# A change to a kernel

A Trainium2 kernel in Tile. Each change is traced through the code before it is run; then its result is given, and at the end why.

## The inputs

From the reference program:

~~~python
D_MODEL = 1024
BATCH = 1
SEQ = 1024
DEPTH = 2
HEAD_DIM = 64
N_MIXERS = 2
A_Q_HEADS = 16
A_KV_HEADS = 4
A_HALF_WINDOW = 128
B_GROUPS = ((128, 1), (512, 4), (2048, 16))
B_Q_HEADS = 8
B_KV_HEADS = 2
D_FF = -(-8 * D_MODEL // (3 * 256)) * 256
A_QKV = (A_Q_HEADS + 2 * A_KV_HEADS) * HEAD_DIM
B_QKV = len(B_GROUPS) * (B_Q_HEADS + 2 * B_KV_HEADS) * HEAD_DIM
A_OUT = A_Q_HEADS * HEAD_DIM
B_OUT = B_Q_HEADS * HEAD_DIM
N_A_LAYERS = (DEPTH + 1) // 2
N_B_LAYERS = DEPTH // 2
RMS_EPS = 1e-6
NEG = -1e30
kernel_name = "hybrid_window_dilated_alibi_encoder"
_drawn_inputs = setup_inputs
def setup_inputs(seed: int = 0) -> dict:
    key = jax.random.key(seed)
    ks = jax.random.split(key, 16)
    D = D_MODEL
    nrm = lambda k, shape, scale: jax.random.normal(k, shape, jnp.float32) * scale
    return {
        "x": nrm(ks[0], (BATCH, SEQ, D), 1.0),
        "c": nrm(ks[1], (BATCH, D), 1.0),
        "ada_w": nrm(ks[2], (DEPTH, D, 6 * D), 0.5 * D ** -0.5),
        "ada_b": nrm(ks[3], (DEPTH, 6 * D), 0.1),
        "norm_mix": 1.0 + nrm(ks[4], (DEPTH, D), 0.05),
        "norm_ffn": 1.0 + nrm(ks[5], (DEPTH, D), 0.05),
        "ffn_w_in": nrm(ks[6], (DEPTH, D, 2 * D_FF), D ** -0.5),
        "ffn_w_out": nrm(ks[7], (DEPTH, D_FF, D), D_FF ** -0.5),
        "a_w_in": nrm(ks[8], (N_A_LAYERS, D, A_QKV), D ** -0.5),
        "a_w_out": nrm(ks[9], (N_A_LAYERS, A_OUT, D), A_OUT ** -0.5),
        "a_sink": nrm(ks[10], (N_A_LAYERS, A_Q_HEADS), 0.5),
        "b_w_in": nrm(ks[11], (N_B_LAYERS, D, B_QKV), D ** -0.5),
        "b_w_out": nrm(ks[12], (N_B_LAYERS, B_OUT, D), B_OUT ** -0.5),
        "final_norm": 1.0 + nrm(ks[13], (D,), 0.05),
    }
def setup_inputs(seed=0):
    import zlib
    import numpy as np
    out = dict(_drawn_inputs(seed))
    spreads = {}
    factors = {'norm_mix': 5.23, 'a_sink': 64.0}
    for name, (base, spread) in spreads.items():
        noise = np.random.default_rng([zlib.crc32(name.encode()), seed]).standard_normal(out[name].shape)
        drawn = base * np.exp(spread * noise) if base else spread * noise
        out[name] = jnp.asarray(drawn.astype(out[name].dtype))
    for name, factor in factors.items():
        out[name] = (out[name] * factor).astype(out[name].dtype)
    return out
~~~

## The kernel

This version passes the check below. Parts that the changes do not touch are left out, as marked.

~~~python
from collections import deque
from contextlib import ExitStack
import concourse.bass as bass
import concourse.tile as tile
from concourse import mybir
F = mybir.dt.float32
R = mybir.dt.float32r
I32 = mybir.dt.int32
AF = mybir.ActivationFunctionType
ALU = mybir.AluOpType
AX = mybir.AxisListType
P = 128
D = 1024
KT = D // P
T = 1024
HT = 512
NF = 22
# ... lines 18 to 20 left out
SLOPE_A = [2.0 ** (-8.0 * k / 16) for k in range(1, 17)]
SLOPE_B = [2.0 ** (-8.0 * k / 24) for k in range(1, 25)]
# ... lines 23 to 25 left out
V_NM, V_NF, V_FN, V_C, V_AB = 0, 16, 32, 40, 48
V_W = 144
N_FIRST = 6
FIRST_D = ((0, 1), (1, 1), (2, 2), (4, 2), (6, 2))
def f32(ap):
    return ap.bitcast(F)
def halves(t):
    return slice(t * HT, (t + 1) * HT)
def head_rows(par):
    return slice(64 * par, 64 * par + 64), slice(64 - 64 * par, 128 - 64 * par)
class Trunk:
    def __init__(self, ctx, tc, a, out, layers=(0, 1)):
        self.tc, self.nc, self.a, self.out, self.layers = tc, tc.nc, a, out, layers
        self.ctx = ctx
        self.w_low = self.nc.gpsimd
        self.t2 = 3
        self.plan, self.ready = deque(), deque()
    def sb(self, name):
        return self.tc.tile_pool(name=name, bufs=1, reuse_waits="tile")
    def psum(self, name):
        return self.tc.tile_pool(name=name, bufs=1, space=bass.MemoryType.PSUM, reuse_waits="tile")
    def setup(self):
        nc, ctx, a = self.nc, self.ctx, self.a
# ... lines 49 to 54 stand in the diff
        self.vec = c.tile([P, V_W], F, name="vec")
        self.ones = c.tile([P, P], F, name="ones")
        self.cond = c.tile([P, KT], F, name="cond")
        self.mod = c.tile([P, 2, 48], F, name="mod")
        self.gain = c.tile([P, 2, 2, KT], F, name="gain")
        self.sink = c.tile([P, 2, 16], F, name="sink")
# ... lines 61 to 63 left out
        nc.scalar.activation(self.cond, self.vec[:, V_C:V_C + KT], AF.Silu)
# ... lines 65 to 69 left out
    def ada_columns(self, layer, acc, tr, pool, cols):
# ... lines 71 to 75 left out
        ps = self.psn.tile([P, HT], F, name="ps_n", tag="n")
# ... lines 77 to 79 left out
        bias = self.vec[:, V_AB + 48 * layer:V_AB + 48 * layer + 48]
# ... lines 81 to 85 left out
    def ada_steps(self, layer, chunks, pool, bufs=2):
        nc = self.nc
        for c in chunks:
            acc = pool.tile([P, D], F, name="ada_acc", tag="ada_acc", bufs=1)
            for k in range(KT):
                w = pool.tile([P, D], F, name="ada_w", tag="ada_w", bufs=bufs)
                nc.sync.dma_start(w, self.a["ada_w"][layer, k * P:(k + 1) * P, c * D:(c + 1) * D])
                s = self.cond[:, k:k + 1]
                if k == 0:
                    nc.vector.tensor_scalar(acc, w, s, None, op0=ALU.mult)
                else:
                    nc.vector.scalar_tensor_tensor(acc, w, s, acc, op0=ALU.mult, op1=ALU.add)
                yield
            tr = pool.tile([P, D], F, name="ada_t", tag="ada_w", bufs=bufs)
            self.ada_columns(layer, acc, tr, pool, slice(8 * c, 8 * c + 8))
            if c in (1, 4):
                self.ada_gain(layer, c // 3, 0, KT)
            yield
    def split_w(self, w, raw):
        self.nc.scalar.activation(w[:, 0], raw, AF.Copy)
        self.w_low.tensor_tensor(w[:, 1], raw, f32(w[:, 0]), op=ALU.subtract)
    def load_w(self, src, w):
        pool, n = self.raw[0]
        self.raw.rotate(1)
        raw = pool.tile([P, D], F, name="raw", tag="raw", bufs=n)
# ... lines 111 to 113 left out
    def fetch(self):
        key = self.plan.popleft()
        src = self.a[key[0]][key[1:]]
        self.ready.append((key, self.load_w(src, self.main.tile([P, 2, D], R, name="w", tag="w", bufs=2))))
# ... lines 118 to 123 left out
    def new_ssq(self, pool):
        return pool.tile([P, HT], F, name="ssq", tag="ssq", bufs=1)
    def square(self, x, k, ssq, pool):
        nc = self.nc
        if k == 0:
            nc.scalar.activation(ssq, x, AF.Square)
        else:
            sq = pool.tile([P, HT], F, name="sq", tag="t2", bufs=self.t2)
            nc.scalar.activation(sq, x, AF.Square)
            nc.vector.tensor_tensor(ssq, ssq, sq, op=ALU.add)
    def rms(self, ssq, pool):
        nc = self.nc
        ps = self.psn.tile([P, HT], F, name="ps_n", tag="n")
        for j in range(4):
            nc.tensor.matmul(ps[:, j:j + 1], lhsT=ssq[:, j * P:(j + 1) * P], rhs=self.ones[:, 0:1], start=True, stop=True)
        st = self.main.tile([P, 3, 4], F, name="st", tag="nst", bufs=2)
        v, y, t = st[:, 0], st[:, 1], st[:, 2]
        nc.scalar.activation(v, ps[:, 0:4], AF.Copy, bias=EPS, scale=1.0 / D)
        nc.gpsimd.tensor_scalar(y.bitcast(I32), v.bitcast(I32), -0.5, float(0x5F3759DF), op0=ALU.mult, op1=ALU.add)
        for _ in range(3):
            nc.gpsimd.tensor_tensor(t, y, y, op=ALU.mult)
            nc.gpsimd.tensor_tensor(t, t, v, op=ALU.mult)
            nc.gpsimd.tensor_scalar(t, t, -0.5, 1.5, op0=ALU.mult, op1=ALU.add)
            nc.gpsimd.tensor_tensor(y, y, t, op=ALU.mult)
        dg = pool.tile([P, HT], F, name="dg", tag="t2", bufs=self.t2)
        for j in range(4):
            nc.vector.tensor_scalar(dg[:, j * P:(j + 1) * P], self.ident, y[:, j:j + 1], None, op0=ALU.mult)
        rb = self.psn.tile([P, HT], F, name="ps_n", tag="n")
        nc.tensor.matmul(rb, lhsT=self.ones, rhs=dg, start=True, stop=True)
        return rb
    def htile(self, shape, dtype=R):
        return self.main.tile([P] + shape, dtype, name="h", tag="h", bufs=8)
    def modulate(self, x, k, rb, layer, j, pool, h):
        nc = self.nc
        sh = self.mod[:, layer, 24 * j + k:24 * j + k + 1]
        t = pool.tile([P, HT], F, name="ht", tag="t2", bufs=self.t2)
        nc.vector.scalar_tensor_tensor(t, x, self.gain[:, layer, j, k:k + 1], rb, op0=ALU.mult, op1=ALU.mult)
        nc.scalar.activation(h[0], t, AF.Identity, bias=sh)
        nc.vector.scalar_tensor_tensor(h[1], t, sh, f32(h[0]), op0=ALU.add, op1=ALU.subtract)
    def new_h(self):
        out = []
        for _ in range(KT // 2):
# ... lines 166 to 176 stand in the diff
        mm(ps, lhsT=w[0], rhs=x[0], start=first, stop=False)
        mm(ps, lhsT=w[0], rhs=x[1], start=False, stop=False)
        mm(ps, lhsT=w[1], rhs=x[0], start=False, stop=last)
    def project(self, ps, w, h, n=KT):
        wv = w.rearrange("p s (k f) -> p s k f", f=P)
# ... lines 182 to 209 stand in the diff
        act = self.act_tiles(f)[0]
        s = self.pool.tile([P, HT], F, name="silu", tag="t2", bufs=self.t2)
        nc.scalar.activation(s, gate, AF.Silu)
        u = self.pool.tile([P, HT], F, name="u", tag="t2", bufs=self.t2)
        nc.vector.tensor_tensor(u, s, up, op=ALU.mult)
        nc.scalar.activation(act[:, 0, halves(t)], u, AF.Copy)
        nc.vector.tensor_tensor(act[:, 1, halves(t)], u, f32(act[:, 0, halves(t)]), op=ALU.subtract)
    def up(self, f, ts=(0, 1)):
        pss = {}
        for gu in range(2):
            w = self.weight("ffn_w_in", self.layer, f, gu)
            for t in ts:
                pss[gu, t] = ps = self.bank()
                self.project(ps, w, self.hf[t])
                self.step()
        for t in ts:
            self.swiglu(f, t, pss[0, t], pss[1, t])
        if 1 in ts:
            self.load_w(self.a["ffn_w_out"][self.layer, f * P:(f + 1) * P, :], self.act_tiles(f)[1])
    def down(self, fs, finish=None):
        for t in range(2):
            ssq = self.new_ssq(self.pool) if finish else None
            for d in range(KT):
                dd = slice(d * P, (d + 1) * P)
                ps = self.bank()
                for f in fs:
                    act, wo = self.acts[f]
                    self.acc3(ps, (wo[:, 0, dd], wo[:, 1, dd]), (act[:, 0, halves(t)], act[:, 1, halves(t)]), f == fs[0], f == fs[-1])
                self.residual(self.xs[t][d], ps, self.layer, 5, d)
                if finish:
# ... lines 240 to 247 stand in the diff
        prev = None
        for blk in blocks:
            for i, f in enumerate(blk):
                self.up(f, (1,) if f < early else (0, 1))
# ... lines 252 to 255 left out
    def probs(self, psp, att, qs, kh, kl, rows, lo, hi, bias, sink, n, l, width, bufs):
        nc = self.nc
        pt = [att.tile([P, width], F, name="p", tag="p", bufs=bufs) for _ in range(4)]
        for g in range(4):
            ps = psp.tile([P, HT], F, name="ps_s", tag="s", bufs=2)
            nc.tensor.matmul(ps[:, lo:hi], lhsT=qs[g], rhs=kh, start=True, stop=False)
            nc.tensor.matmul(ps[:, lo:hi], lhsT=qs[g][rows], rhs=kl, start=False, stop=True)
# ... lines 263 to 277 stand in the diff
                nc.vector.tensor_scalar(pt[g][:, lo:hi], pt[g][:, lo:hi], r[:, g:g + 1], None, op0=ALU.mult)
            else:
                nc.scalar.activation(pt[g][:, lo:hi], pt[g][:, lo:hi], AF.Copy, scale=r[:, g:g + 1])
        return pt
    def weigh(self, psp, att, pt, chunks, out, low, par):
        nc = self.nc
        own, other = head_rows(par)
        po = psp.tile([P, HT], F, name="ps_o", tag="o", bufs=1)
        for i, (col, v) in enumerate(chunks):
            tp = psp.tile([P, HT], F, name="ps_t", tag="t", bufs=2)
            for g in range(4):
                nc.tensor.transpose(tp[:, g * P:(g + 1) * P], pt[g][:, col:col + P], self.ident)
            pp = att.tile([P, 2, HT], R, name="pp", tag="pp", bufs=3)
# ... lines 291 to 296 left out
        nc.vector.tensor_tensor(out, pv[other], low, op=ALU.add)
    def stack_q(self, ps, par, out, view=lambda ap: ap):
# ... lines 299 to 301 left out
        nc.vector.scalar_tensor_tensor(out[other], view(ps[own]), 0.125, f32(out[own]), op0=ALU.mult, op1=ALU.subtract)
    def bias_tiles(self, pool, dist, slopes, bufs):
        bs = []
        for s in slopes:
            b = pool.tile([P, 384], F, name="bias", tag="bias", bufs=bufs)
# ... lines 307 to 324 stand in the diff
        att = self.att = self.kqv.enter_context(self.sb("att_a"))
        self.kh = [att.tile([P, T], R, name=f"kh{i}") for i in range(4)]
        self.kl = [att.tile([P, T], R, name=f"kl{i}") for i in range(2)]
        self.vt = att.tile([P, 8, 4, P], R, name="vt")
        self.q = {}
# ... lines 330 to 337 stand in the diff
            xs = [[], []]
            def load_x(t, i):
                xs[t].append(self.htile([4, HT], F) if (t, i) == (1, 0) else st.tile([P, 4, HT], F, name="xs", tag="xs", bufs=2))
                nc.sync.dma_start(xs[t][i], a["x"][4 * i:4 * i + 4, :, halves(t)].rearrange("k p q -> p k q"))
            def tiles(t):
                return [xs[t][k // 4][:, k % 4] for k in range(KT)]
            for i in range(2):
                load_x(0, i)
            self.setup_late()
            ssq = self.new_ssq(st)
# ... lines 348 to 354 stand in the diff
            def load_ada(d0, n):
                ws = []
                for i in range(n):
                    w = self.htile([2 * D], F)
                    nc.sync.dma_start(w, a[f"ada_w0_{d0}"][:, 2 * i * D:2 * (i + 1) * D])
                    ws += [w[:, c:c + 2 * P * n] for c in range(0, 2 * D, 2 * P * n)]
                wss.append(ws)
            for c in FIRST_D[:2]:
                load_ada(*c)
            for ci, (d0, n) in enumerate(FIRST_D):
                ws = wss[ci]
# ... lines 366 to 382 left out
                for j in range(2):
                    c = slice(8 * j + d0, 8 * j + d0 + n)
                    nc.vector.tensor_tensor(self.mod[:, 0, c], pa[:, j * n:j * n + n], self.vec[:, V_AB:V_AB + 48][:, c], op=ALU.add)
                self.ada_gain(0, 0, d0, d0 + n)
                for d in range(d0, d0 + n):
                    raw = st.tile([P, N_FIRST * P], F, name="raw1", tag="raw1", bufs=3)
                    nc.sync.dma_start(raw, a["a_w_first"][d])
                    self.modulate(tiles(0)[d], d, rb, 0, 0, st, h[0][d])
                    wf = self.main.tile([P, 2, D], R, name="w", tag="w", bufs=2)[:, :, 0:N_FIRST * P]
                    self.split_w(wf, raw)
                    for i in range(N_FIRST):
                        c = slice(i * P, (i + 1) * P)
# ... lines 395 to 401 stand in the diff
            for i in range(2, N_FIRST):
                self.q_out_a((i - 2) // 4, (i - 2) % 4, 0, pss[i])
        return h
    def k_out_a(self, j, t, ps):
        nc = self.nc
        for par in range(2):
            own, other = head_rows(par)
            hd = self.kh[2 * j + par]
            nc.scalar.activation(hd[own, halves(t)], ps[own], AF.Copy)
            nc.scalar.activation(hd[other, halves(t)], ps[own], AF.Copy)
            nc.vector.tensor_tensor(self.kl[j][own, halves(t)], ps[own], f32(hd[own, halves(t)]), op=ALU.subtract)
    def q_out_a(self, p, g, t, ps):
        for par in range(2):
            o = self.att.tile([P, HT], R, name="q", tag="q", bufs=16)
            self.stack_q(ps, par, o)
            self.q[(p, g, par, t)] = o
    def layer_a(self, h, x_src):
        nc, a, sb = self.nc, self.a, self.sb
        self.t2 = 4
# ... lines 421 to 442 stand in the diff
            bg = self.ada_steps(0, (2, 3, 4), pre, 4)
            def step(n):
                for _ in range(n):
                    next(bg, None)
            for g in range(4):
                if 2 + 4 + g >= N_FIRST:
                    q_tile(1, g, 0)
                    step(2)
            w = pre.tile([P, 2, KT, 256], R, name="wv")
# ... lines 452 to 468 stand in the diff
            p, par, t = hd // 2, hd % 2, b // 4
            lo, hi = (0 if b > 0 else P), (384 if b < 7 else 256)
            k0 = (b - 1) * P
            own, _ = head_rows(par)
            c = slice((b % 4) * P, (b % 4) * P + P)
            ml = wk.tile([P, 2, 4], F, name="ml", tag="ml", bufs=6)
            return self.probs(psp, wk, [q[(p, g, par, t)][:, c] for g in range(4)], kh[hd][:, k0 + lo:k0 + hi], kl[p][own, k0 + lo:k0 + hi],
                              own, lo, hi, bias, [self.sink[:, s, 4 * hd:4 * hd + 4] for s in range(2)], ml[:, 0], ml[:, 1], 384, 11)
        def second(hd, b, pt, oT):
# ... lines 478 to 480 left out
            os = wk.tile([P, HT], F, name="os", tag="t2", bufs=self.t2)
            osv = os.rearrange("p (g q) -> p g q", q=P)
            self.weigh(psp, wk, pt, [(c * P, vt[:, b - 1 + c, hd]) for c in cs], osv[own], osv[other], par)
            osv = osv[own]
            c = slice((b % 4) * P, (b % 4) * P + P)
            nc.scalar.activation(oT[p][0][own, :, c], osv, AF.Copy)
# ... lines 487 to 496 stand in the diff
        units = [(t, hd, b) for t in range(2) for hd in range(4) for b in range(4 * t, 4 * t + 4)]
        pend = deque()
        done = 0
        for i, (t, hd, b) in enumerate(units):
            if i % 16 == 0:
                oTs.append([[self.htile([4, HT]) for _ in range(2)] for _ in range(2)])
            if b % 4 == 0:
                bias = self.bias_tiles(wk, dist, SLOPE_A[4 * hd:4 * hd + 4], 6)
            pend.append((hd, b, first(hd, b, bias), oTs[t]))
# ... lines 506 to 513 left out
        while fill:
            fill.popleft()()
# ... lines 516 to 524 stand in the diff
            out_proj(ps, d, oTs[1])
            x = self.xs[1][d]
# ... lines 527 to 535 stand in the diff
        dram = self.dram
        vd = dram.tile([T, 3, 2, P], F, name="vd")
        qd = dram.tile([3, 4, 2, P, T], F, name="qd")
        od = [None, dram.tile([P, 4, T], F, name="od1"), dram.tile([P, 4, T], F, name="od2")]
        sd = [[dram.tile([2, 64, 64], F, name=f"sd{t}_{i}") for i in range(3)] for t in range(2)]
        ad = [[dram.tile([8, HT], F, name=f"ad{t}_{i}") for i in range(3)] for t in range(2)]
# ... lines 542 to 559 stand in the diff
            off, n = DIST[gi]
            dist[gi] = kp.tile([P, n], F, name=f"dist{gi}")
# ... lines 562 to 567 left out
        def part(gi, t, ap):
            if gi == 0:
                return ap[:, halves(t)]
# ... lines 571 to 583 stand in the diff
                src = view(gi)(ps[own])
                nc.scalar.activation(part(gi, t, kh[par][own]), src, AF.Copy)
# ... lines 586 to 592 stand in the diff
            nc.scalar.activation(vs[:, :, 0:64], pv, AF.Copy)
# ... lines 594 to 625 stand in the diff
            v = wk.tile([P, 8, P], R, name="v", tag="v", bufs=3)
            src = vd[:, gi, kv]
            if gi == 0:
                nc.sync.dma_start(f32(v[:, 1:8]), src[64:T - 64].rearrange("(c p) d -> p c d", p=P))
                nc.sync.dma_start(f32(v[64:128, 0]), src[0:64])
                nc.sync.dma_start(f32(v[0:64, 0]), src[T - 64:T])
            elif gi == 1:
                for r in range(4):
                    nc.sync.dma_start(f32(v[:, 2 * r:2 * r + 2]), src.rearrange("(c p r) d -> r p c d", p=P, r=4)[r])
# ... lines 635 to 638 left out
        def first(gi, kv, u, q2, bias, v):
            own, _ = head_rows(kv)
            kh, kl = ks[gi]
            lo, hi, k0, bo = 0, 256, 0, 0
# ... lines 643 to 646 left out
            elif gi == 1:
                k0 = (u // 2) * 256
                bo = 0 if u % 2 else P
# ... lines 650 to 653 left out
            ml = wk.tile([P, 2, 4], F, name="ml", tag="ml", bufs=6)
            su = u if gi != 1 else u % 2 * 4 + u // 2
# ... lines 656 to 662 stand in the diff
                if lo:
                    nc.gpsimd.memset(pt[g][:, 0:lo], 0.0)
                if gi == 0 and hi < 256:
                    nc.gpsimd.memset(pt[g][:, hi:256], 0.0)
            return pt, chunks
        def second(gi, kv, u, pt, chunks):
            own, other = head_rows(kv)
            os = wk.tile([P, 4, P], F, name="os", tag="os", bufs=3)
# ... lines 671 to 675 left out
        def stat_out(gi, t):
            n = 64 if gi == 2 else 32
            so = wk.tile([64, 2, P], F, name="so", tag="so", bufs=1)
            for s in range(2):
                tp = psp.tile([P, HT], F, name="ps_t", tag="t", bufs=2)
                src = stats[gi][:, s].rearrange("p k g u -> p (k g) u")
                tq = tp[0:n, 0:P]
                dst = sd[t][gi][s]
# ... lines 684 to 699 left out
        def combine(t):
# ... lines 701 to 704 left out
            ml = wk.tile([64, 2, 3, 64], F, name="ml_all", tag="ml_all", bufs=1)
            for gi in range(3):
                nc.sync.dma_start(ml[:, :, gi], sd[t][gi].rearrange("s p j -> p s j"))
            wt = wk.tile([64, 3, 64], F, name="wt", tag="wt", bufs=1)
            top = wk.tile([64, 2, 64], F, name="top", tag="top", bufs=1)
            for s in range(2):
                nc.vector.tensor_copy(wt[:, 1].rearrange("p (i r) -> p i r", r=4), ml[:, s, 1].rearrange("p (r i) -> p i r", r=4))
                nc.vector.tensor_copy(wt[:, 2].rearrange("p (i u r) -> p i u r", u=8, r=2), ml[:, s, 2].rearrange("p (u r i) -> p i u r", u=8, r=2))
                nc.vector.tensor_copy(ml[:, s, 1:3], wt[:, 1:3])
            m, l = ml[:, 0], ml[:, 1]
            nc.vector.tensor_tensor(top[:, 0], m[:, 0], m[:, 1], op=ALU.min)
            nc.vector.tensor_tensor(top[:, 0], top[:, 0], m[:, 2], op=ALU.min)
# ... lines 717 to 725 stand in the diff
                nc.vector.tensor_tensor(wt[:, gi], wt[:, gi], top[:, 1], op=ALU.mult)
                nc.sync.dma_start(ad[t][gi].rearrange("h (c j) -> (h c) j", j=64), wt[:, gi])
                al.append(self.htile([4, HT], F))
                for kv in range(2):
                    nc.sync.dma_start(al[gi][64 * kv:64 * kv + 64], ad[t][gi][4 * kv:4 * kv + 4].unsqueeze(0).broadcast_to([64, 4, HT]))
            oT = [self.htile([4, HT]) for _ in range(2)]
            for g in range(4):
                s = wk.tile([P, HT], F, name="s", tag="t2", bufs=self.t2)
                w2 = wk.tile([P, HT], F, name="w2", tag="t2", bufs=self.t2)
                w3 = wk.tile([P, HT], F, name="w3", tag="t2", bufs=self.t2)
                nc.vector.tensor_tensor(w3.rearrange("p (i j r) -> p j r i", j=8, r=2), o3[:, g].rearrange("p (j r i) -> p j r i", r=2, i=32),
                                        al[2][:, g].rearrange("p (i j r) -> p j r i", j=8, r=2), op=ALU.mult)
                nc.vector.tensor_tensor(w2.rearrange("p (i r) -> p r i", r=4), o2[:, g].rearrange("p (r i) -> p r i", r=4),
                                        al[1][:, g].rearrange("p (i r) -> p r i", r=4), op=ALU.mult)
                nc.vector.tensor_tensor(s, o1[t][:, g], al[0][:, g], op=ALU.mult)
                nc.gpsimd.tensor_tensor(w2, w2, w3, op=ALU.add)
                nc.vector.tensor_tensor(s, s, w2, op=ALU.add)
                nc.scalar.activation(oT[0][:, g], s, AF.Copy)
                nc.vector.tensor_tensor(oT[1][:, g], s, f32(oT[0][:, g]), op=ALU.subtract)
            return [(oT[0][:, g], oT[1][:, g]) for g in range(4)]
        wcur = {}
        def out_proj(ps, d, oT):
# ... lines 748 to 757 stand in the diff
        for gi in (1, 0):
            fill.extend([lambda gi=gi, t=t: k_tile(gi, t) for t in range(2)])
            if gi:
                fill.extend([lambda gi=gi, g=g, t=t: q_tile(gi, g, t) for g in range(4) for t in range(2)])
            else:
                fill.extend([lambda gi=gi, g=g, t=t: q_tile(gi, g, t) for t in range(2) for g in range(4)])
        fill.extend([lambda d=d: out_0(d) for d in range(KT)])
        units = [(2, kv, u) for kv in range(2) for u in range(8)]
        units += [(1, kv, u) for kv in range(2) for u in range(8)]
# ... lines 767 to 777 left out
        for i, (gi, kv, u) in enumerate(units):
# ... lines 779 to 787 left out
            if u % (8 if gi else 4) == 0:
                bias = self.bias_tiles(wk, dist[gi], SLOPE_B[8 * gi + 4 * kv:8 * gi + 4 * kv + 4], 5)
# ... lines 790 to 796 stand in the diff
                done += 1
            if len(pend) > 2:
# ... lines 799 to 801 left out
        stat_out(0, 1)
        oTs[1] = combine(1)
# ... lines 804 to 811 stand in the diff
            out_proj(ps, d, oTs[1])
            x = self.xs[1][d]
# ... lines 814 to 822 stand in the diff
        if self.layers[0] == 0:
            h = self.start()
        else:
            h = self.start_plain()
        x_src = a["x"]
        for n, layer in enumerate(self.layers):
            self.w_low = nc.gpsimd
            early = (self.layer_a if layer == 0 else self.layer_b)(h, x_src)
            self.w_low = nc.vector
            last = n == len(self.layers) - 1
            h = []
            x_src = None if last else self.dram.tile([KT, P, T], F, name="xd")
            def finish(t, ssq):
                if last:
                    rb = self.rms(ssq, self.pool)
                    for k in range(KT):
                        y = self.pool.tile([P, HT], F, name="y", tag="t2", bufs=self.t2)
# ... lines 840 to 853 stand in the diff
            for _ in self.ada_steps(1, range(6), st):
                pass
            for t in range(2):
                ssq = self.new_ssq(st)
                xs = [st.tile([P, HT], F, name=f"xs{t}_{k}") for k in range(KT)]
                for k in range(KT):
                    nc.sync.dma_start(xs[k], a["x"][k, :, halves(t)])
                    self.square(xs[k], k, ssq, st)
                h.append(self.norm_half(xs, ssq, 1, 0, st))
# ... lines 863 to 927 left out
~~~

## The check

Each version is built for the chip and then run in the instruction-level simulator with its race detector on. The run must end, and the outputs must be finite and agree with the reference within bounds. A version can fail by a data race, a semaphore race, a deadlock, NaN or inf, wrong values, a read of memory that it has not written, or a refusal by the build. The simulator fills memory that was never written with NaN and refuses most reads of bytes that still belong to an earlier tile. Tile gives a tile its slot at its first write; tiles of one tag take their slots in the order in which the code first writes them, while other ready work may be reordered; a deadlock over slots is found when the kernel is built.

## Change 1, to the kernel above

~~~diff
--- before.py
+++ after.py
@@ -49,6 +49,7 @@
         self.const = ctx.enter_context(self.sb("const"))
         self.main = ctx.enter_context(self.sb("main"))
         self.psn = ctx.enter_context(self.psum("psn"))
+        self.banks = deque([(self.psn, 2)])
         self.dram = ctx.enter_context(self.tc.tile_pool(name="dram", bufs=1, space=bass.MemoryType.DRAM))
         c = self.const
         self.cst = c.tile([P, C_W], F, name="cst")
@@ -166,11 +167,12 @@
             h = self.htile([2, 2, HT])
             out += [(h[:, 0, 0], h[:, 0, 1]), (h[:, 1, 0], h[:, 1, 1])]
         return out
-    def norm_half(self, xs, ssq, layer, j, pool):
+    def norm_half(self, xs, ssq, layer, j, pool, later=0):
         rb = self.rms(ssq, pool)
         h = self.new_h()
-        for k in range(KT):
-            self.modulate(xs[k], k, rb, layer, j, pool, h[k])
+        with self.tc.high_priority(offset=-later):
+            for k in range(KT):
+                self.modulate(xs[k], k, rb, layer, j, pool, h[k])
         return h
     def acc3(self, ps, w, x, first, last):
         mm = self.nc.tensor.matmul
@@ -182,28 +184,32 @@
         for k in range(n):
             self.acc3(ps, (wv[:, 0, k], wv[:, 1, k]), h[k], k == 0, k == n - 1)
     def project_rows(self, ps, w, h, c):
+        ws = [(v[:, 0, k], v[:, 1, k]) for v in w for k in range(v.shape[2])]
         for k in range(KT):
-            self.acc3(ps, (h[k][0][:, c], h[k][1][:, c]), (w[:, 0, k], w[:, 1, k]), k == 0, k == KT - 1)
+            self.acc3(ps, (h[k][0][:, c], h[k][1][:, c]), ws[k], k == 0, k == KT - 1)
     def residual(self, x, ps, layer, c, d):
         self.nc.vector.scalar_tensor_tensor(x, ps, self.mod[:, layer, c * 8 + d:c * 8 + d + 1], x, op0=ALU.mult, op1=ALU.add)
     def ffn_begin(self, layer, name):
         self.layer = layer
         self.fes = ExitStack()
-        self.pool = self.fes.enter_context(self.sb("ffn_" + name))
+        px0, self.pact, self.paux, self.pool, px1 = (self.fes.enter_context(self.sb(n + name)) for n in ("x0_", "act_", "aux_", "ffn_", "x1_"))
         self.psf = self.fes.enter_context(self.psum("psf_" + name))
-        self.raw = deque([(self.pool, 2)])
-        self.xs = [[self.pool.tile([P, HT], F, name=f"x{t}_{k}") for k in range(KT)] for t in range(2)]
+        self.raw = deque([(self.main, 1), (self.paux, 1)])
+        self.banks = deque([(self.psn, 2)] * 2 + [(self.psf, 5)] * 5)
+        self.xs = [[pool.tile([P, HT], F, name=f"x{t}_{k}") for k in range(KT)] for t, pool in enumerate((px0, px1))]
         self.hf = [None, None]
         self.acts = {}
         self.bg = None
     def bank(self):
-        return self.psf.tile([P, HT], F, name="ps_d", tag="d", bufs=7)
+        pool, n = self.banks[0]
+        self.banks.rotate(-1)
+        return pool.tile([P, HT], F, name="ps_d", tag="d", bufs=n)
     def step(self):
         if self.bg is not None:
             next(self.bg, None)
     def act_tiles(self, f):
         if f not in self.acts:
-            self.acts[f] = (self.pool.tile([P, 2, T], R, name="act", tag="act", bufs=3), self.pool.tile([P, 2, D], R, name="wo", tag="wo", bufs=3))
+            self.acts[f] = (self.pact.tile([P, 2, T], R, name="act", tag="act", bufs=3), self.pact.tile([P, 2, D], R, name="wo", tag="wo", bufs=3))
         return self.acts[f]
     def swiglu(self, f, t, gate, up):
         nc = self.nc
@@ -240,8 +246,8 @@
                     self.square(self.xs[t][d], d, ssq, self.pool)
             if finish:
                 finish(t, ssq)
-    def plan_ffn(self, layer, early):
-        self.plan.extend(("ffn_w_in", layer, f, gu) for f in [*range(early), *range(NF)] for gu in range(2))
+    def plan_up(self, layer, *fs):
+        self.plan.extend(("ffn_w_in", layer, f, gu) for f in fs for gu in range(2))
     def ffn(self, early, finish):
         todo = []
         blocks = [[0]] + [[f, f + 1] for f in range(1, NF - 3, 2)] + [[NF - 3, NF - 2, NF - 1]]
@@ -263,15 +269,16 @@
             nc.vector.tensor_tensor_reduce(pt[g][:, lo:hi], ps[:, lo:hi], bias[g][:, lo:hi], -1.0,
                                            -NEG if sink is None else sink[1][:, g:g + 1],
                                            op0=ALU.add, op1=ALU.min, accum_out=n[:, g:g + 1])
-        st = att.tile([P, 2, 4], F, name="st", tag="st", bufs=6)
-        e, r = st[:, 0], st[:, 1]
         if sink is not None:
+            st = att.tile([P, 2, 4], F, name="st", tag="st", bufs=6)
+            e, r = st[:, 0], st[:, 1]
             nc.vector.tensor_tensor(e, sink[0], n, op=ALU.add)
             nc.scalar.activation(e, e, AF.Exp)
         for g in range(4):
             nc.scalar.activation(pt[g][:, lo:hi], pt[g][:, lo:hi], AF.Exp, bias=n[:, g:g + 1], scale=-1.0, accum_out=l[:, g:g + 1])
-        if sink is not None:
-            nc.vector.tensor_tensor(l, l, e, op=ALU.add)
+        if sink is None:
+            return pt
+        nc.vector.tensor_tensor(l, l, e, op=ALU.add)
         nc.vector.reciprocal(r, l)
         for g in range(4):
             if g < 3:
@@ -307,18 +314,21 @@
             self.nc.gpsimd.tensor_scalar(b[:, 0:dist.shape[1]], dist, -s, None, op0=ALU.mult)
             bs.append(b)
         return bs
-    def out_spill(self, t, d, ps, layer, x_src, x_dst, pool):
+    def out_spill(self, t, d, ps, layer, x_src, x_dst, ssq, pool):
         nc = self.nc
         x = pool.tile([P, HT], F, name="xst", tag="t2", bufs=self.t2)
         nc.sync.dma_start(x, x_src[d, :, halves(t)])
         self.residual(x, ps, layer, 2, d)
         nc.sync.dma_start(x_dst[d], x)
-    def reload(self, x_src, layer):
-        ssq = self.new_ssq(self.pool)
+        self.square(x, d, ssq, pool)
+    def spilled_h(self, x_src, ssq, layer, pool):
+        rb = self.rms(ssq, pool)
+        h = self.new_h()
         for k in range(KT):
-            self.nc.sync.dma_start(self.xs[0][k], x_src[k])
-            self.square(self.xs[0][k], k, ssq, self.pool)
-        self.hf[0] = self.norm_half(self.xs[0], ssq, layer, 1, self.pool)
+            x = pool.tile([P, HT], F, name="xst", tag="t2", bufs=self.t2)
+            self.nc.sync.dma_start(x, x_src[k])
+            self.modulate(x, k, rb, layer, 1, pool, h[k])
+        return h
     def start(self):
         nc, a = self.nc, self.a
         self.kqv = ExitStack()
@@ -330,8 +340,13 @@
         self.plan.extend(("a_w_q", 1, g) for g in range(4) if 6 + g >= N_FIRST)
         self.plan.extend(("a_w_k", j) for j in range(2))
         self.plan.extend(("a_w_q", p, g) for p in range(2) for g in range(4))
-        self.plan.extend(("a_w_out", d) for _ in range(2) for d in range(KT))
-        self.plan_ffn(0, 1)
+        self.plan.extend(("a_w_out", d) for d in range(KT))
+        self.plan_up(0, 0)
+        self.plan.extend(("a_w_out", d) for d in range(KT))
+        self.plan_up(0, 1)
+        self.plan_up(0, *range(NF))
+        if 1 in self.layers:
+            self.plan_b()
         self.raw2_es = ExitStack()
         self.raw2 = self.raw2_es.enter_context(self.sb("raw2"))
         with self.sb("start") as st, self.psum("ps_start") as psp:
@@ -348,7 +363,7 @@
             for k in range(KT):
                 self.square(tiles(0)[k], k, ssq, st)
             rb = self.rms(ssq, st)
-            pss = [psp.tile([P, HT], F, name=f"ps{i}") for i in range(N_FIRST)]
+            pss = [self.bank() for _ in range(2)] + [psp.tile([P, HT], F, name=f"ps{i}") for i in range(N_FIRST - 2)]
             h = [self.new_h()]
             ssq1 = st.tile([P, HT], F, name="ssq1")
             wss = []
@@ -395,7 +410,7 @@
                         self.acc3(pss[i], (wf[:, 0, c], wf[:, 1, c]), h[0][d], d == 0, d == KT - 1)
             for j in range(2):
                 self.k_out_a(j, 0, pss[j])
-            self.raw = deque([(self.att, 1), (self.raw2, 1)])
+            self.raw = deque([(self.main, 1), (self.raw2, 1)])
             for _ in range(2):
                 self.fetch()
             h.append(self.norm_half(tiles(1), ssq1, 0, 0, st))
@@ -421,22 +436,21 @@
         layer = 0
         es = ExitStack()
         psp = es.enter_context(self.psum("psa"))
+        self.banks = deque([(self.psn, 2)])
         kh, kl, vt, q = self.kh, self.kl, self.vt, self.q
         x_mid = self.dram.tile([KT, P, HT], F, name="x_mid_a")
-        def bank():
-            return psp.tile([P, HT], F, name="ps_d", tag="d", bufs=2)
         def k_tile(j, t):
-            ps = bank()
+            ps = self.bank()
             self.project(ps, self.weight("a_w_k", j), h[t])
             self.k_out_a(j, t, ps)
         def v_tile(w, tb):
-            ps = bank()[:, 0:256]
+            ps = self.bank()[:, 0:256]
             self.project_rows(ps, w, h[tb // 4], slice((tb % 4) * P, (tb % 4) * P + P))
             pv = ps.rearrange("p (h d) -> p h d", d=64)
             nc.scalar.activation(vt[:, tb, :, 0:64], pv, AF.Copy)
             nc.vector.tensor_tensor(vt[:, tb, :, 64:128], pv, f32(vt[:, tb, :, 0:64]), op=ALU.subtract)
         def q_tile(p, g, t):
-            ps = bank()
+            ps = self.bank()
             self.project(ps, self.weight("a_w_q", p, g), h[t])
             self.q_out_a(p, g, t, ps)
         with self.raw2_es, sb("pre") as pre:
@@ -452,17 +466,17 @@
             for i in range(2):
                 self.load_w(a["a_w_v"][i], w[:, :, 4 * i:4 * i + 4].rearrange("p s k f -> p s (k f)"))
             for tb in range(4):
-                v_tile(w, tb)
+                v_tile([w], tb)
                 step(2)
             for j in range(2):
                 k_tile(j, 1)
                 step(2)
             for tb in range(4, 8):
-                v_tile(w, tb)
+                v_tile([w], tb)
                 step(2)
             step(99)
         wk = es.enter_context(sb("work_a"))
-        self.raw = deque([(self.att, 1)])
+        self.raw = deque([(self.main, 1)])
         dist = wk.tile([P, 384], F, name="dist")
         nc.sync.dma_start(dist, a["dist"][:, 0:384])
         def first(hd, b, bias):
@@ -487,10 +501,15 @@
             nc.gpsimd.tensor_tensor(oT[p][1][own, :, c], osv, f32(oT[p][0][own, :, c]), op=ALU.subtract)
         def out_proj(ps, d, oT):
             self.project(ps, self.weight("a_w_out", d), [(oT[k // 4][0][:, k % 4], oT[k // 4][1][:, k % 4]) for k in range(KT)])
+        spill = {}
         def out_0(d):
-            ps = bank()
+            ps = self.bank()
             out_proj(ps, d, oTs[0])
-            self.out_spill(0, d, ps, layer, x_src, x_mid, wk)
+            if d == 0:
+                spill["ssq"] = self.new_ssq(wk)
+            self.out_spill(0, d, ps, layer, x_src, x_mid, spill["ssq"], wk)
+            if d == KT - 1:
+                spill["h"] = self.spilled_h(x_mid, spill["ssq"], layer, wk)
         oTs = []
         fill = deque([lambda p=p, g=g: q_tile(p, g, 1) for p in range(2) for g in range(4)])
         fill.extend([lambda d=d: out_0(d) for d in range(KT)])
@@ -516,9 +535,10 @@
         es.close()
         self.kqv.close()
         self.ffn_begin(layer, "a")
-        self.reload(x_mid, layer)
-        for _ in self.ada_steps(0, (5,), self.pool):
-            pass
+        self.hf[0] = spill["h"]
+        self.up(0, (0,))
+        for k in range(KT):
+            nc.sync.dma_start(self.xs[0][k], x_mid[k])
         ssq = self.new_ssq(self.pool)
         for d in range(KT):
             ps = self.bank()
@@ -527,9 +547,21 @@
             nc.sync.dma_start(x, x_src[d, :, halves(1)])
             self.residual(x, ps, layer, 2, d)
             self.square(x, d, ssq, self.pool)
-        self.up(0, (0,))
+        self.up(1, (0,))
         self.hf[1] = self.norm_half(self.xs[1], ssq, layer, 1, self.pool)
-        return 1
+        for _ in self.ada_steps(0, (5,), self.paux):
+            pass
+        return 2
+    def plan_b(self):
+        for t in range(2):
+            self.plan.append(("b_w_k", 2))
+            self.plan.extend(("b_w_q", 2, g) for g in range(4))
+        self.plan.extend([("b_w_k", 1)] * 2 + [("b_w_q", 1, g) for g in range(4) for t in range(2)])
+        self.plan.extend([("b_w_k", 0)] * 2 + [("b_w_q", 0, g) for t in range(2) for g in range(4)])
+        self.plan.extend(("b_w_out", d) for d in range(4))
+        self.plan_up(1, 0, 1)
+        self.plan.extend(("b_w_out", d) for d in range(4))
+        self.plan_up(1, 2, *range(NF))
     def layer_b(self, h, x_src):
         nc, a, sb = self.nc, self.a, self.sb
         layer = 1
@@ -542,18 +574,9 @@
         x_mid = dram.tile([KT, P, HT], F, name="x_mid_b")
         es = ExitStack()
         psp = es.enter_context(self.psum("psb"))
+        self.banks = deque([(self.psn, 2)])
         kp = es.enter_context(sb("att_b"))
-        for t in range(2):
-            self.plan.append(("b_w_k", 2))
-            self.plan.extend(("b_w_q", 2, g) for g in range(4))
-        self.plan.extend([("b_w_k", 1)] * 2 + [("b_w_q", 1, g) for g in range(4) for t in range(2)])
-        self.plan.extend([("b_w_k", 0)] * 2 + [("b_w_q", 0, g) for t in range(2) for g in range(4)])
-        self.plan.extend(("b_w_out", d) for d in range(4))
-        self.plan.extend(("ffn_w_in", 1, 0, gu) for gu in range(2))
-        self.plan.extend(("b_w_out", d) for d in range(4))
-        self.plan.extend(("ffn_w_in", 1, 1, gu) for gu in range(2))
-        self.plan_ffn(1, 0)
-        self.raw = deque([(kp, 2)])
+        self.raw = deque([(self.main, 1), (kp, 1)])
         stats = [kp.tile([P, 2, 2, 4, 8], F, name=f"stat{i}") for i in range(3)]
         dist = {}
         for gi in range(3):
@@ -571,13 +594,11 @@
             n = (0, 4, 16)[gi]
             w = HT // n
             return ap.rearrange("p (r i) -> p r i", r=n)[:, :, t * w:(t + 1) * w]
-        def bank():
-            return psp.tile([P, HT], F, name="ps_d", tag="d", bufs=2)
         def k_tile(gi, t):
             if gi not in ks:
                 ks[gi] = ([kp.tile([P, T], R, name="kh", tag="kh", bufs=4) for _ in range(2)], kp.tile([P, T], R, name="kl", tag="kl", bufs=2))
             kh, kl = ks[gi]
-            ps = bank()
+            ps = self.bank()
             self.project(ps, self.weight("b_w_k", gi), h[t])
             for par in range(2):
                 own, other = head_rows(par)
@@ -586,7 +607,7 @@
                 nc.scalar.activation(part(gi, t, kh[par][other]), src, AF.Copy)
                 nc.vector.tensor_tensor(part(gi, t, kl[own]), src, f32(part(gi, t, kh[par][own])), op=ALU.subtract)
         def v_tile(w, tb, pool):
-            ps = bank()[:, 0:384]
+            ps = self.bank()[:, 0:384]
             self.project_rows(ps, w, h[tb // 4], slice((tb % 4) * P, (tb % 4) * P + P))
             pv = ps.rearrange("p (h d) -> p h d", d=64)
             vs = pool.tile([P, 6, P], R, name="vs", tag="vs", bufs=2)
@@ -594,32 +615,34 @@
             nc.vector.tensor_tensor(vs[:, :, 64:128], pv, f32(vs[:, :, 0:64]), op=ALU.subtract)
             nc.sync.dma_start(vd[tb * P:(tb + 1) * P].rearrange("p g h d -> p (g h) d"), f32(vs))
         def q_tile(gi, g, t):
-            ps = bank()
+            ps = self.bank()
             self.project(ps, self.weight("b_w_q", gi, g), h[t])
             for par in range(2):
                 o = kp.tile([P, HT], R, name="qo", tag="qo", bufs=3)
                 dst = qd[gi, g, par]
                 n = (1, 4, 16)[gi]
                 self.stack_q(ps, par, o if gi == 0 else o.rearrange("p (r i) -> p r i", r=n), view(gi))
-                if gi == 0:
-                    nc.sync.dma_start(dst[:, halves(t)], f32(o))
-                elif gi == 1:
+                if gi == 1:
                     nc.sync.dma_start(part(1, t, dst), f32(o).rearrange("p (r i) -> p r i", r=4))
                 else:
-                    nc.sync.dma_start(dst.rearrange("p (j u s) -> p u j s", u=2, s=64)[:, t], f32(o).rearrange("p (j s) -> p j s", s=64))
+                    nc.sync.dma_start(dst[:, halves(t)], f32(o))
+        self.w_low = nc.vector
         with sb("pre_b") as pre:
-            w = pre.tile([P, 2, KT, 384], R, name="wv")
+            raws = [pre.tile([P, 768], F, name="rawv", tag="rawv", bufs=2) for _ in range(4)]
+            w = []
             for t in range(2):
                 k_tile(2, t)
+                for g in range(4):
+                    q_tile(2, g, t)
+                    if t == 0:
+                        w.append(pre.tile([P, 2, 768], R, name=f"wv{g}"))
+                        nc.sync.dma_start(raws[g], a["b_w_v"][g])
+                        self.split_w(w[g], raws[g])
                 if t == 0:
-                    for i in range(4):
-                        raw = pre.tile([P, 768], F, name="rawv", tag="rawv", bufs=2)
-                        nc.sync.dma_start(raw, a["b_w_v"][i])
-                        self.split_w(w[:, :, 2 * i:2 * i + 2].rearrange("p s k f -> p s (k f)"), raw)
+                    w = [x.rearrange("p s (k f) -> p s k f", f=384) for x in w]
                 for tb in range(4 * t, 4 * t + 4):
                     v_tile(w, tb, pre)
-                for g in range(4):
-                    q_tile(2, g, t)
+        self.w_low = nc.gpsimd
         self.t2 = 3
         wk = es.enter_context(sb("work_b"))
         def v_load(gi, kv):
@@ -656,7 +679,7 @@
             m, l = stats[gi][:, 0, kv, :, su], stats[gi][:, 1, kv, :, su]
             qs = [q2[:, g, (u % 2) * P:(u % 2) * P + P] for g in range(4)]
             pt = self.probs(psp, wk, qs, kh[kv][:, k0 + lo:k0 + hi], kl[own, k0 + lo:k0 + hi], own, lo, hi,
-                            [b[:, bo:] for b in bias], None, ml[:, 0], ml[:, 1], 256, 11)
+                            [b[:, bo:] for b in bias], None, ml[:, 0], ml[:, 1], 256, 9)
             nc.gpsimd.tensor_copy(m, ml[:, 0])
             nc.gpsimd.tensor_copy(l, ml[:, 1])
             for g in range(4):
@@ -717,9 +740,9 @@
             for gi in range(3):
                 nc.vector.tensor_tensor(wt[:, gi], top[:, 0], m[:, gi], op=ALU.subtract)
             nc.scalar.activation(wt, wt, AF.Exp)
-            nc.vector.tensor_tensor(wt, wt, l, op=ALU.mult)
-            nc.vector.tensor_tensor(top[:, 1], wt[:, 0], wt[:, 1], op=ALU.add)
-            nc.vector.tensor_tensor(top[:, 1], top[:, 1], wt[:, 2], op=ALU.add)
+            nc.vector.tensor_tensor(l, wt, l, op=ALU.mult)
+            nc.vector.tensor_tensor(top[:, 1], l[:, 0], l[:, 1], op=ALU.add)
+            nc.vector.tensor_tensor(top[:, 1], top[:, 1], l[:, 2], op=ALU.add)
             nc.vector.reciprocal(top[:, 1], top[:, 1])
             al = []
             for gi in range(3):
@@ -748,10 +771,15 @@
             if d % 2 == 0:
                 wcur[0] = self.weight("b_w_out", d // 2)
             self.project(ps, wcur[0].rearrange("p s (e f) -> p s e f", e=2)[:, :, d % 2], oT, 4)
+        spill = {}
         def out_0(d):
-            ps = bank()
+            ps = self.bank()
             out_proj(ps, d, oTs[0])
-            self.out_spill(0, d, ps, layer, x_src, x_mid, wk)
+            if d == 0:
+                spill["ssq"] = self.new_ssq(wk)
+            self.out_spill(0, d, ps, layer, x_src, x_mid, spill["ssq"], wk)
+            if d == KT - 1:
+                spill["h"] = self.spilled_h(x_mid, spill["ssq"], layer, wk)
         o1 = [wk.tile([P, 4, HT], F, name=f"o1_{t}") for t in range(2)]
         oTs = [None, None]
         fill = deque()
@@ -790,7 +818,14 @@
                 v = v_load(gi, kv)
             if u % 2 == 0:
                 q2 = wk.tile([P, 4, 256], R, name="q2", tag="q2", bufs=2)
-                nc.sync.dma_start(f32(q2), qd[gi, :, kv, :, u * P:(u + 2) * P].rearrange("g p c -> p g c"))
+                src = qd[gi, :, kv].rearrange("g p c -> p g c")
+                if gi == 2:
+                    for i in range(2):
+                        for t in range(2):
+                            c, d = 64 * (2 * i + t), t * HT + 64 * (u + i)
+                            nc.sync.dma_start(f32(q2[:, :, c:c + 64]), src[:, :, d:d + 64])
+                else:
+                    nc.sync.dma_start(f32(q2), src[:, :, u * P:(u + 2) * P])
             pend.append((gi, kv, u) + first(gi, kv, u, q2, bias, v))
             while done < want(i) - 1e-9:
                 fill.popleft()()
@@ -804,8 +839,11 @@
         es.close()
         self.t2 = 4
         self.ffn_begin(layer, "b")
-        self.reload(x_mid, layer)
+        self.hf[0] = spill["h"]
         self.up(0, (0,))
+        for k in range(KT):
+            nc.sync.dma_start(self.xs[0][k], x_mid[k])
+        self.up(1, (0,))
         ssq = self.new_ssq(self.pool)
         for d in range(KT):
             ps = self.bank()
@@ -814,9 +852,9 @@
             nc.sync.dma_start(x, x_src[d, :, halves(1)])
             self.residual(x, ps, layer, 2, d)
             self.square(x, d, ssq, self.pool)
-        self.up(1, (0,))
+        self.up(2, (0,))
         self.hf[1] = self.norm_half(self.xs[1], ssq, layer, 1, self.pool)
-        return 2
+        return 3
     def run(self):
         nc, a = self.nc, self.a
         self.setup()
@@ -840,14 +878,15 @@
                         nc.vector.scalar_tensor_tensor(y, self.xs[t][k], self.vec[:, V_FN + k:V_FN + k + 1], rb, op0=ALU.mult, op1=ALU.mult)
                         nc.sync.dma_start(self.out[k, :, halves(t)], y)
                 else:
-                    h.append(self.norm_half(self.xs[t], ssq, self.layers[n + 1], 0, self.pool))
+                    h.append(self.norm_half(self.xs[t], ssq, self.layers[n + 1], 0, self.pool, 200 * t))
                     for k in range(KT):
                         nc.sync.dma_start(x_src[k, :, halves(t)], self.xs[t][k])
-            self.bg = None if last else self.ada_steps(self.layers[n + 1], (1, 0, 2, 3, 4, 5), self.pool)
+            self.bg = None if last else self.ada_steps(self.layers[n + 1], (1, 0, 2, 3, 4, 5), self.paux)
             self.ffn(early, finish)
             self.fes.close()
     def start_plain(self):
         nc, a = self.nc, self.a
+        self.plan_b()
         self.setup_late()
         h = []
         with self.sb("startp") as st:
~~~

### Trace

1. The diff, hunk by hunk.
 - `setup`: `self.banks` over `psn`, tag "d", 2 buffers.
 - `norm_half`: a `later` priority offset around the modulate loop.
 - `project_rows`: takes a list of weight views. `ffn_begin`: five SBUF pools, `raw` from `main` and `paux`, seven banks rotated.
 - `plan_ffn` becomes `plan_up`, and layer 1's plan moves to `plan_b`.
 - `probs`: returns unnormalised rows when `sink` is None.
 - `out_spill` squares into a carried `ssq`. `spilled_h` replaces `reload` and allocates four tag-"h" tiles before the attention pools close.
 - `start`, `layer_a`: `self.bank()`, raw from `main`, `spill`, and a reordered FFN start.
 - `layer_b`: the same, with `q` of group 2 stored by halves, "p" reduced from 11 to 9, `combine` reweighted, and v weights loaded between q tiles.
 - `run`: `later` is 200*t and `ada_steps` uses `paux`. `start_plain`: calls `plan_b`.

2. PSUM banks. `psn` holds "n" with 1 buffer and "d" with 2, so 3 banks. In attention the other tags are "s" 2, "t" 2 and "o" 1, giving 8 in all. In the FFN, `psf` has 5, again 8. The rotation visits `psn` twice and `psf` five times, matching the buffer counts. `start` takes two from `bank()` and four from `psp`, the same six accumulators.

3. Weight order. Does the plan match the calls? Layer 0 runs q(1,g), k, q(p,g,1), eight `a_w_out` in `out_0`, `up(0,(0,))`, eight more `a_w_out`, `up(1,(0,))`, then f = 0..21. The plan has these in that order. `layer_b` calls `k_tile(2,t)` and four `q_tile(2,g,t)` per half, then groups 1 and 0, four `b_w_out`, `up(0)` and `up(1)`, four `b_w_out`, `up(2)`, then all f with `early` 3. `plan_b` lists exactly that. The body of `weight` is left out.

4. `project_rows`. In layer 0, `[w]` has `v.shape[2]` = 8, so eight pairs. In layer 1, four views of [P,2,2,384] give eight pairs. The views are taken at t = 0 after all four `split_w` calls and before `v_tile`. Every byte is written first.

5. Group 2 of q. The store puts element j*64+s of half t at column t*512+j*64+s. The load for i, t reads d = 64*(u+i)+512*t into c = 64*(2i+t). For u = 6, i = 1, t = 1, d = 960 and c = 192, which is j = 7, second half, last quarter. The old layout put j*128+t*64+s at the same place, so values agree.

6. Unnormalised softmax. With `l` the raw sum, `l = wt*l`, the denominator is the sum over groups and the factor is `wt/denominator`. Multiplied by unnormalised outputs, this is the same combination as before. The in-place `l` write is elementwise on one access pattern. It is correct.

7. Tag "p" at 9. Unit i's tile g = 1 reuses the slot of unit i-2's g = 0. `second(i-2)` is written later in the code, but needs its own p tiles and "t", "o", "pp", "os", and no p tile of a later unit. Eight slots cover units i-1 and i, so the order can advance.

8. Space in `work_a`, which gains `ssq`. `main`: 16384+65536+128+4096 = 86144. Constants without `cst`: 1760. `att_a`: 16384+8192+16384+32768 = 73728. `work_a`: 1536+9216+16896+12288+8192+192+192+2048 = 50560. The sum is 212192 against about 212,800 (the Trainium skill's SBUF page gives 224 KiB less 16 KiB of scratch). That leaves about 600 bytes for `cst`, whose width is left out. A 128-column identity takes 512 of them, so this is tight but not shown to overflow.

9. Tag "h" in layer 0, 8 slots of 8 KiB. `h[0]` and `h[1]` fill 8. `oTs[0]` (4) and `oTs[1]` (4) replace them. `spilled_h` calls `new_h`, 4 tiles, after the last `out_0` has read `oTs[0]`, so `oTs[1]` + `hf[0]` = 8. `hf[1]` follows the last read of `oTs[1]`. It fits exactly.

10. Tag "h" in layer 1. Does the same hold? `combine` allocates `al.append(self.htile([4, HT], F))` three times and `oT = [self.htile([4, HT]) for _ in range(2)]`, at least 5 tiles live together (how `o2` and `o3` are held is left out). `combine(0)` meets no `hf[0]`, and the old `h` tiles are dead by then.

11. Where does `spilled_h` stand relative to `combine(1)`? It runs in `out_0(7)`, taken from `fill`. In the old numbering `combine(1)` is line 803 and `es.close()` is line 804; `out_0` uses `wk` and `spill["h"]` is read straight after. So `fill` must be drained before `combine(1)`, and `new_h`'s first writes precede those of `combine(1)`. The old code called `reload` only after `es.close()`, so its `new_h` followed `combine(1)`.

12. Count at `combine(1)`: `hf[0]` holds 4, `al` 3 makes 7, `oT[0]` 8, and `oT[1]` has no slot. Can `al` be released first by reordering? Its reads run through g = 3. At g = 0, `s` is held until `oT[1][:, 0]` is written from it. With `self.t2 = 3` in this phase, w3(0), w2(0) and s(0) take the three slots. w3(1) and w2(1) can follow, but s(1) needs s(0)'s slot. So `al[0][:, 1]` is never read and g = 2 never starts.

13. Can `hf[0]` be released instead? Its last readers are the `up` calls through f = 21. Before them in tag "w" (2 slots, in code order) come the `b_w_out` weights whose projection reads `oTs[1]`, which is the result of `combine(1)`. `up(0,(1,))` also needs `hf[1]`, built from the same result. The cycle closes: `oT[1]` waits for a slot, and every slot waits on work after `oT[1]`.

14. Remaining places. The FFN pools total the same as before apart from names. The reload of `self.xs[0][k]` from `x_mid` follows writes that Tile tracks, and precedes the first `residual` on it in `down`. The priority offset changes order, not dependences.

15. Forecast: the over-subscribed "h" tag in `combine(1)` is met on every schedule and is found when slots are allotted. The tight `work_a` space is only a possible fault. The expected first failure is a deadlock over slots.

Verdict before the run: it deadlocks (chance of passing: 7 in 100).

### Result

The version deadlocked.

~~~text
DeadlockException: Deadlock detected!
Tile raw_13788 (needed by I-13789, InstDMACopy from kernel.py::112) is waiting for a slot of tag 'raw' (without tag= or offset=, a tile's tag is its name) of pool 'main' (bufs=1); all of that tag's slots are held by raw_13718.
Tile h_13559 (needed by I-13560, InstDMACopy from kernel.py::753) is waiting for a slot of tag 'h' (without tag= or offset=, a tile's tag is its name) of pool 'main' (bufs=8); all of that tag's slots are held by h_13384, h_13385, h_13386, h_13387, h_13521, h_13523, h_13549, h_13554.
If the tiles on a line above must be live at the same time, raise bufs= for their tag or give some of them another tag.
  line 962, in kernel: with tile.TileContext(nc) as tc, ExitStack() as ctx:
~~~

## Trying a fix

Steps 11 to 13 found it. h_13384 to h_13387 are likely `hf[0]`; line 753 is the `al` DMA. h_13559 is likely `al[2]`, the two before it `al`, h_13521 and h_13523 `o2` and `o3`. The stalled raw_13788 likely follows.

~~~diff
--- before.py
+++ after.py
@@ -779,6 +779,4 @@
                 spill["ssq"] = self.new_ssq(wk)
             self.out_spill(0, d, ps, layer, x_src, x_mid, spill["ssq"], wk)
-            if d == KT - 1:
-                spill["h"] = self.spilled_h(x_mid, spill["ssq"], layer, wk)
         o1 = [wk.tile([P, 4, HT], F, name=f"o1_{t}") for t in range(2)]
         oTs = [None, None]
@@ -837,4 +835,5 @@
         stat_out(0, 1)
         oTs[1] = combine(1)
+        spill["h"] = self.spilled_h(x_mid, spill["ssq"], layer, wk)
         es.close()
         self.t2 = 4
~~~

`combine(1)` then likely holds seven of eight "h" slots: two inputs, three `al`, two `oT`. The four tiles of `new_h` come after, as `al` and the inputs retire, leaving six held. `spilled_h` still runs before `es.close()`, with `wk` open and no added bytes. `ssq` stays live through `combine(1)`, but no other `ssq` is made there. A remaining risk is a separate slot cycle behind the `raw` line, or a numerical fault the build stop hid. Chance of passing: 79 in 100.

The patched version passed the check.

The run confirms the pass: taking the four tiles after `combine(1)` cures the fault. It does not prove the reading of left-out lines, such as `o2` and `o3` under "h", and the patched version was not run on a chip. The patch gives up a part of the change: in layer 1 the early `hf[0]` no longer comes ahead of `combine(1)`. It still comes before `es.close()`, and `layer_a` keeps its early placement.

## Why change 1 failed

The rule is one slot per live tile of a tag, as the message says. A tile cannot get a slot when every release depends on work behind that tile. Here the first product of each `g` reads `al[2]`, so the first two `al` are not released, and the early tiles are read by the `up` calls, some of which stand behind projections from `oTs[1]`.

With the inputs likely under "h", the demand was 4 + 2 + 3 + 2 = 11 against eight. Before the change, `reload` took its four tiles only after `es.close()`, so `combine(1)` wanted about seven.

On a chip. The build stops while the instructions are being ordered, so no program exists and nothing reaches a chip.

The trace in hindsight. Step 11 decided it: `spilled_h` now precedes `combine(1)`. The cause is right, but the blocked tile is not.

Step 12, "`al` 3 makes 7, `oT[0]` 8, and `oT[1]` has no slot": the message has four, two more, then likely two `al`; the third `al` waits, and no `oT` is reached. Its "g = 2 never starts" understates this: g = 0 cannot finish without `al[2]`. Its "s(1) needs s(0)'s slot" is false even on its own premise: once `nc.gpsimd.tensor_tensor(w2, w2, w3, op=ALU.add)` has run for g = 1, the slot of w3(1) is free for s(1), so `al[0][:, 1]` would be read, g = 2 would start with w3(2), and the stall would come at w2(2); no `al` would be released either way. Step 13 repeats "`oT[1]` waits for a slot".

Step 14, "The FFN pools total the same": one 4096-byte `raw` moved from them to `main`.

Steps 10 and 11 rested on left-out lines, the holders of `o2` and `o3` and the draining of `fill`; the message's ids fit both. Step 8's tight space is settled: the patched version keeps that layout and passes.

To carry over. When a change creates long-lived tiles earlier, recount every tile of that tag live at each later allocation up to their last read, including tiles in helpers that the change leaves alone, and check whether any release depends on the blocked allocation.
